# A change to a kernel

A Trainium2 kernel in Tile. Each change is traced through the code before it is run; then its result is given, and at the end why.

## The inputs

From the reference program:

~~~python
D_MODEL = 2048
BATCH = 1
SEQ = 256
DEPTH = 1
GRID_W = 64
N_MEM = 256
NA_HEADS = 8
NA_HEAD_DIM = 128
NA_MAX_ROWS = 8
NA_COLS = 16
RET_HEADS = 8
RET_QK_DIM = 128
RET_V_DIM = 256
RET_CHUNK = 128
ROPE_BASE = 10000.0
XA_HEADS = 4
XA_HEAD_DIM = 256
D_FF = 4 * D_MODEL
N_BRANCH = 3
EPS = 1e-6
NA_W = NA_HEADS * NA_HEAD_DIM
RET_QK_W = RET_HEADS * RET_QK_DIM
RET_V_W = RET_HEADS * RET_V_DIM
XA_W = XA_HEADS * XA_HEAD_DIM
IN_SPLITS = (NA_W, NA_W, NA_W, RET_QK_W, RET_QK_W, RET_V_W, RET_V_W, XA_W, D_MODEL, D_MODEL, D_MODEL)
D_IN = sum(IN_SPLITS)
kernel_name = 'hybrid_na_retention_memxattn_encoder'
_drawn_inputs = setup_inputs
def setup_inputs(seed: int = 0) -> dict:
    key = jax.random.key(seed)
    ks = jax.random.split(key, 24)
    f32 = jnp.float32
    def nrm(k, shape, scale):
        return jax.random.normal(k, shape, f32) * scale
    def gain(k, shape):
        return 1.0 + 0.02 * jax.random.normal(k, shape, f32)
    e = 5.0 + np.arange(RET_HEADS, dtype=np.float32)
    base_logit = jnp.asarray(np.log(np.power(2.0, e) - 1.0).astype(np.float32))
    return {
        'x': nrm(ks[0], (BATCH, SEQ, D_MODEL), 1.0),
        'mem': nrm(ks[1], (BATCH, N_MEM, D_MODEL), 1.0),
        'norm_mix_g': gain(ks[2], (DEPTH, D_MODEL)),
        'w_in': nrm(ks[3], (DEPTH, D_MODEL, D_IN), D_MODEL ** -0.5),
        'na_q_norm_g': gain(ks[4], (DEPTH, NA_HEAD_DIM)),
        'na_k_norm_g': gain(ks[5], (DEPTH, NA_HEAD_DIM)),
        'na_rpb': nrm(ks[6], (DEPTH, NA_HEADS, 2 * NA_MAX_ROWS - 1, 2 * NA_COLS - 1), 0.02),
        'ret_decay_logit_fwd': base_logit[None] + nrm(ks[7], (DEPTH, RET_HEADS), 0.01),
        'ret_decay_logit_bwd': base_logit[None] + nrm(ks[8], (DEPTH, RET_HEADS), 0.01),
        'ret_gn_g': gain(ks[9], (DEPTH, RET_V_W)),
        'mem_norm_g': gain(ks[10], (DEPTH, D_MODEL)),
        'w_mem_kv': nrm(ks[11], (DEPTH, D_MODEL, 2 * XA_W), D_MODEL ** -0.5),
        'xa_q_norm_g': gain(ks[12], (DEPTH, XA_HEAD_DIM)),
        'xa_k_norm_g': gain(ks[13], (DEPTH, XA_HEAD_DIM)),
        'w_br_na': nrm(ks[14], (DEPTH, NA_W, D_MODEL), NA_W ** -0.5),
        'w_br_ret': nrm(ks[15], (DEPTH, RET_V_W, D_MODEL), RET_V_W ** -0.5),
        'w_br_mem': nrm(ks[16], (DEPTH, XA_W, D_MODEL), XA_W ** -0.5),
        'w_out': nrm(ks[17], (DEPTH, D_MODEL, D_MODEL), D_MODEL ** -0.5),
        'norm_ffn_g': gain(ks[18], (DEPTH, D_MODEL)),
        'w_ff1': nrm(ks[19], (DEPTH, D_MODEL, D_FF), D_MODEL ** -0.5),
        'w_ff2': nrm(ks[20], (DEPTH, D_FF, D_MODEL), D_FF ** -0.5),
    }
def setup_inputs(seed=0):
    import zlib
    import numpy as np
    out = dict(_drawn_inputs(seed))
    spreads = {}
    factors = {'norm_mix_g': 3.82,
     'na_q_norm_g': 113.234,
     'na_k_norm_g': 35.403,
     'na_rpb': 200.0,
     'ret_gn_g': 22.584,
     'mem_norm_g': 21.984,
     'xa_q_norm_g': 21.981,
     'xa_k_norm_g': 8.0,
     'norm_ffn_g': 12.071}
    for name, (base, spread) in spreads.items():
        noise = np.random.default_rng([zlib.crc32(name.encode()), seed]).standard_normal(out[name].shape)
        drawn = base * np.exp(spread * noise) if base else spread * noise
        out[name] = __import__('jax').numpy.asarray(drawn.astype(out[name].dtype))
    for name, factor in factors.items():
        out[name] = (out[name] * factor).astype(out[name].dtype)
    return out
~~~

## The kernel

This version passes the check below. Parts that the changes do not touch are left out, as marked.

~~~python
import math
from contextlib import ExitStack
import numpy as np
from numpy.lib.stride_tricks import sliding_window_view
import concourse.bass as bass
import concourse.tile as tile
from concourse import mybir
from concourse.masks import make_identity
from concourse._compat import with_exitstack
F32 = mybir.dt.float32
F32R = mybir.dt.float32r
AF = mybir.ActivationFunctionType
ALU = mybir.AluOpType
AX = mybir.AxisListType
P = 128
D = 2048
S = 256
NT = S // P
KT = D // P
CW = 512
UK = 2
# ... lines 22 to 24 left out
RET_H, RET_QK, RET_V = 8, 128, 256
XA_H, XA_D = 4, 256
EPS = 1e-6
GAINS = [("g_mix", KT), ("g_ffn", KT), ("g_mem", KT), ("g_gn", KT), ("ret_logits", 2 * RET_H),
         ("gq", 1), ("gk", 1), ("gxq", 2), ("gxk", 2)]
TABLES = [("mask", S), ("cos", NT * 64), ("sin", NT * 64), ("dist_f", 3 * P), ("dist_b", 3 * P)]
class Task:
    def __init__(self, gen, after=()):
        self.gen = gen
        self.after = list(after)
        self.done = False
# ... lines 36 to 38 left out
    def step(self, now):
        try:
            want = next(self.gen)
        except StopIteration:
            self.done = True
            return
        self.want, delay = want if want is not None else (None, 1)
        self.not_before = now + delay
@with_exitstack
def encoder_layer(ctx: ExitStack, tc: tile.TileContext, a, out):
    nc = tc.nc
    const = ctx.enter_context(tc.tile_pool(name="const", bufs=1))
    wp = ctx.enter_context(tc.tile_pool(name="wp", bufs=4))
# ... lines 52 to 57 stand in the diff
    f = lambda t: t.bitcast(F32)
    def load_pack(name, parts, after=None):
        t = const.tile([P, sum(w for _, w in parts)], F32, name=f"c_{name}")
        if after is not None:
            nc.vector.tensor_copy(t[:, 0:1], after)
        nc.scalar.dma_start(t, a[name])
        c, views = 0, {}
# ... lines 65 to 68 left out
    cst = load_pack("gains", GAINS)
# ... lines 70 to 72 left out
    def split(hi, lo, src, scale=None):
        if scale is None:
            nc.scalar.activation(hi, src, AF.Copy)
            nc.vector.tensor_tensor(lo, src, f(hi), op=ALU.subtract)
        else:
            nc.scalar.activation(hi, src, AF.Copy, scale=scale)
            nc.vector.scalar_tensor_tensor(lo, src, scale, f(hi), op0=ALU.mult, op1=ALU.subtract)
    def mm3(o, lh, ll, rh, rl, start, stop):
        nc.tensor.matmul(o, lhsT=lh, rhs=rh, start=start, stop=False)
        nc.tensor.matmul(o, lhsT=lh, rhs=rl, start=False, stop=False)
        nc.tensor.matmul(o, lhsT=ll, rhs=rh, start=False, stop=stop)
    def t2(name, dt=F32):
        return wk.tile([P, NT, S], dt, name=name, tag="t2")
    def t2f(name):
        return t2(name).rearrange("p t s -> p (t s)")
# ... lines 88 to 94 stand in the diff
        def quads(self, i):
# ... lines 96 to 101 stand in the diff
    neg_half = const.tile([P, 8], F32, name="neg_half")
    nc.vector.memset(neg_half, -0.5)
    def rsqrt_mean(ss, n, count, dst=None):
        u = st.tile([P, 8], F32, name="rs_u")
        y0 = st.tile([P, 8], F32, name="rs_y0")
        t = st.tile([P, 8], F32, name="rs_t")
        y = st.tile([P, 8], F32, name="rs_y") if dst is None else dst
        nc.gpsimd.tensor_scalar(u[:, :n], ss, 1.0 / count, EPS, op0=ALU.mult, op1=ALU.add)
        nc.gpsimd.tensor_tensor(y0[:, :n], u[:, :n], neg_half[:, :n], op=ALU.pow)
        nc.vector.tensor_tensor(t[:, :n], y0[:, :n], y0[:, :n], op=ALU.mult)
        nc.vector.tensor_tensor(t[:, :n], t[:, :n], u[:, :n], op=ALU.mult)
# ... lines 113 to 115 left out
    hT = Lhs("hT")
    r_x = const.tile([P, 8], F32, name="r_x")
    r_m = const.tile([P, 8], F32, name="r_m")
    def load_T(src, k0, n=UK):
        xt = t2("xt_in")
        for j in range(0, UK, n):
            nc.sync.dma_start(xt[:, j:j + n, :], src[:, k0 + j:k0 + j + n, :])
        return xt
# ... lines 124 to 126 left out
    def stats_task(src, dst):
# ... lines 128 to 140 left out
        s2 = st.tile([P, NT], F32, name="s2")
        nc.vector.tensor_reduce(s2, ss, axis=AX.X, op=ALU.add)
        rsqrt_mean(s2, NT, D, dst)
    tasks = []
    def spawn(gen, after=()):
        t = Task(gen, after)
        tasks.append(t)
        return t
# ... lines 149 to 160 left out
    units = []
    def flat(t):
        return t.rearrange("p k c -> p (k c)")
    def by_k(t, halves):
        return (flat(t).rearrange("p (b k c) -> p k b c", b=2, k=UK) if halves
                else t.rearrange("p k (b c) -> p k b c", b=2))
    def chunk(w, x, nkt, done, to=None, halves=False):
        nu = nkt // UK
        state = {"halves": halves}
        for u in range(nu):
            (units if to is None else to).append((w, u, x, u * UK, u == 0, u == nu - 1, done, state))
    class Product:
        def __init__(self, mm, acts):
            self.mm, self.acts = mm, acts
# ... lines 175 to 179 left out
    def issue(i):
# ... lines 181 to 183 left out
        raw = wp.tile([P, UK * CW], F32, name="raw", bufs=5)
# ... lines 185 to 192 left out
    def split_w(raw):
        hi = wp.tile([P, UK, CW], F32R, name="w_hi")
        lo = wp.tile([P, UK, CW], F32R, name="w_lo")
        split(flat(hi), flat(lo), raw)
        return hi, lo
    def do_split(i):
# ... lines 199 to 202 left out
        raw = raws.pop(i)
        hi = wp.tile([P, UK, CW], F32R, name="w_hi")
        lo = wp.tile([P, UK, CW], F32R, name="w_lo")
# ... lines 206 to 208 left out
    def do_mm(i):
# ... lines 210 to 212 left out
        _, _, x, k0, first, last, done, state = units[i]
        if first:
            state["acc"] = [ps_m.tile([P, CW], F32, name=f"acc{t}") for t in range(NT)]
        hi, lo = (by_k(t, state["halves"]) for t in splits.pop(i))
# ... lines 217 to 223 left out
    ident = const.tile([P, P], F32, name="ident")
    def transposes(src, blocks):
        pt = ps_t.tile([P, 4, P], F32, name="pt")
        for j, b in enumerate(blocks):
            nc.tensor.transpose(pt[:, j, :], src[:, b * P:(b + 1) * P], ident)
        return pt
    def new_T(name):
        return [quad(f"{name}_{x}") for x in ("hi", "lo")]
    def normed_T(acc, r, width, gains, dstT):
        nh = CW // width
        raw = []
# ... lines 235 to 238 left out
        def go():
# ... lines 240 to 260 left out
            for t in range(NT):
                pt = transposes(raw[t], range(4))
# ... lines 263 to 268 left out
    def new_v():
        return [quad(f"v_{x}").rearrange("p a s -> p (a s)").rearrange("p (t c) -> p t c", t=NT)
                for x in ("hi", "lo")]
    def evac_v(acc, r, v):
        for t in range(NT):
            split(v[0][:, t, :], v[1][:, t, :], acc[t], r[:, t:t + 1])
    def transposed_split(e):
        pt = ps_t.tile([P, 2, S], F32, name="pt")
# ... lines 277 to 286 left out
        nc.scalar.activation(e, src, AF.Exp, bias=nm, accum_out=sm)
# ... lines 288 to 290 left out
    na_env = {}
    def na_head(h, qkT, j, v, hv, oT):
# ... lines 293 to 297 left out
        s = ps_s.tile([P, NT, S], F32, name="ps")
# ... lines 299 to 311 left out
        o = ps_s.tile([P, NT, S], F32, name="ps")
# ... lines 313 to 316 left out
    def xa_head(h, qT, kT, v, j, oT):
        yield "ps", 2
        s = ps_s.tile([P, NT, S], F32, name="ps")
        for qt in range(NT):
            q = slice(qt * P, (qt + 1) * P)
            for dt in range(2):
                mm3(s[:, qt, :], qT[0][:, 2 * j + dt, q], qT[1][:, 2 * j + dt, q],
                    kT[0][:, 2 * j + dt, :], kT[1][:, 2 * j + dt, :], dt == 0, dt == 1)
        ee = t2("e_exp")
        for qt in range(NT):
            m = st.tile([P, 1], F32, name="m")
            nc.vector.tensor_reduce(m, s[:, qt, :], axis=AX.X, op=ALU.max)
            softmax_rows(ee[:, qt, :], s[:, qt, :], m)
        yield "pt", 3
        pT = transposed_split(ee)
        yield "ps", 2
        o = ps_s.tile([P, NT, S], F32, name="ps")
        for dt in range(2):
            c = slice(j * XA_D + dt * P, j * XA_D + (dt + 1) * P)
            for kt in range(NT):
                mm3(o[:, dt, :], v[0][:, kt, c], v[1][:, kt, c], pT[0][:, kt, :], pT[1][:, kt, :],
# ... lines 338 to 345 stand in the diff
        V.scalar_tensor_tensor(ax, x, -1.0, x, op0=ALU.mult, op1=ALU.max)
        nc.scalar.activation(z, ax, AF.Exp, scale=-1.0)
        V.tensor_scalar(p_, z, 2.0, None, op0=ALU.add)
        V.reciprocal(p_, p_)
        V.tensor_tensor(s_, z, p_, op=ALU.mult)
        V.tensor_tensor(q, s_, s_, op=ALU.mult)
        V.tensor_scalar(p_, q, 1.0 / 19.0, None, op0=ALU.mult)
        yield
        for c in (17, 15, 13, 11, 9, 7, 5, 3):
            V.scalar_tensor_tensor(p_, p_, 1.0 / c, q, op0=ALU.add, op1=ALU.mult)
# ... lines 356 to 377 stand in the diff
            bv = b.rearrange("p (n x d) -> p n x d", x=2, d=64)
            sb4 = sin.unsqueeze(1).broadcast_to([P, 4, 64])
            nc.vector.scalar_tensor_tensor(
                q.rearrange("p (n d) -> p n d", d=64), acc[t].rearrange("p (n d) -> p n d", d=64),
                rt, cos.unsqueeze(1).broadcast_to([P, 8, 64]), op0=ALU.mult, op1=ALU.mult)
            nc.vector.scalar_tensor_tensor(bv[:, :, 0, :], av[:, :, 1, :], rt, sb4, op0=ALU.mult, op1=ALU.mult)
            nc.vector.scalar_tensor_tensor(bv[:, :, 1, :], av[:, :, 0, :], rt, sb4, op0=ALU.mult, op1=ALU.mult)
# ... lines 385 to 397 stand in the diff
        s = ps_s.tile([P, NT, S], F32, name="ps")
        for kt in range(NT):
            k = slice(kt * P, (kt + 1) * P)
            mm3(s[:, kt, :], qkT[0][:, 2 + j, k], qkT[1][:, 2 + j, k], qkT[0][:, j, :], qkT[1][:, j, :], True, True)
        pr = t2("pr")
        for kt in range(NT):
            nc.vector.tensor_tensor(pr[:, kt, :], s[:, kt, :], Fd[h][:, P * (1 - kt):P * (1 - kt) + S], op=ALU.mult)
        prT = [t2(f"prT_{x}", F32R) for x in ("hi", "lo")]
        split(prT[0], prT[1], pr)
        yield "ps", 2
        o = ps_s.tile([P, NT, S], F32, name="ps")
# ... lines 409 to 426 left out
        pt = ps_t.tile([P, 2, S], F32, name="pt")
# ... lines 428 to 433 left out
    def w_chunk(name, c):
        return a[name][c]
    def consts_task():
        make_identity(nc, ident)
        nc.vector.tensor_scalar_mul(cst["gq"], cst["gq"], NA_D ** -0.5)
        nc.vector.tensor_scalar_mul(cst["gxq"], cst["gxq"], XA_D ** -0.5)
# ... lines 440 to 443 left out
    spawn(consts_task())
    spawn(stats_task(a["x"], r_x))
    memT = Lhs("memT")
    def mem_task():
        xt = []
        for k in range(0, KT + 2 * UK, UK):
            if k < KT:
                xt.append(load_T(a["memT"], k))
            if k >= 2 * UK:
                split_T(memT, xt.pop(0), cst["g_mem"], k - 2 * UK)
# ... lines 454 to 464 stand in the diff
            T = new_T("na_qkT")
            st_g["T"].append(T)
            st_g["tasks"].append(spawn(normed_T(acc, r_x, NA_D, [
                (slice(0, 2), cst["gq"][:, 0:1]), (slice(2, 4), cst["gk"][:, 0:1])], T)))
# ... lines 469 to 516 stand in the diff
                        for t in range(NT):
                            yield "pt", 2 - t
# ... lines 519 to 557 stand in the diff
                k = 8 * half + 2 * b
                xn = t2("xn")
                for t in range(NT):
                    nc.scalar.activation(xn[:, t, :], env["x1", k // 4][:, t, (k % 4) * P:(k % 4 + 2) * P], AF.Copy,
                                         scale=r2[:, t:t + 1])
                yield "pt", 1
                pt = ps_t.tile([P, 2, S], F32, name="pt")
                for t in range(NT):
                    for j in range(2):
                        nc.tensor.transpose(pt[:, j, t * P:(t + 1) * P], xn[:, t, j * P:(j + 1) * P], ident)
                yy = t2("h2y")
# ... lines 569 to 586 stand in the diff
            for t in range(NT):
                nc.vector.tensor_tensor(x1[:, t, :], acc[t], x1[:, t, :], op=ALU.add)
            def go():
                for t in range(NT):
                    junk = t2f("junk")
                    nc.scalar.activation(junk, x1[:, t, :], AF.Square, accum_out=ss2[:, t, c:c + 1])
                if c == 3:
                    s = st.tile([P, NT], F32, name="s2")
                    nc.vector.tensor_reduce(s, ss2, axis=AX.X, op=ALU.add)
                    rsqrt_mean(s, NT, D, r2)
                for jj in range(2):
                    yield "pt", 2 - jj
                    pt = ps_t.tile([P, 2, S], F32, name="pt")
                    for t in range(NT):
                        for j in range(2):
                            k = 4 * c + 2 * jj + j
                            nc.tensor.transpose(pt[:, j, t * P:(t + 1) * P], x1[:, t, (k % 4) * P:(k % 4 + 1) * P], ident)
                    for j in range(2):
                        k = 4 * c + 2 * jj + j
                        split(*env["h2T"].at(k), pt[:, j, :], cst["g_ffn"][:, k:k + 1])
                if c == 3:
                    spawn(forms_task())
# ... lines 609 to 614 left out
    def ff1_units(c):
        return [a["w_ff1"][2 * c:2 * c + 2, k // 2, :, k % 2 * CW:(k % 2 + 1) * CW].rearrange("b p x -> p b x")
                for k in range(KT // UK)]
    for c in range(2):
        def done_f1(acc, c=c):
# ... lines 620 to 624 left out
            def go():
                for t in range(NT):
                    nc.scalar.activation(ys[t], ys[t], AF.Square)
                for t in range(NT):
                    yield "pt", 1
                    put_f(0, c, t, ys[t], ps_t.tile([P, 4, P], F32, name="pt"))
# ... lines 631 to 633 left out
    for p in range(NPAIR):
        for c in range(4):
            def done_f2(acc, c=c, p=p):
                x1 = env["x1", c]
                for t in range(NT):
                    last = p == NPAIR - 1
                    n = 2 if last and c == 3 and t == NT - 1 else 1
                    for b in range(n):
                        bs = slice(b * CW // n, (b + 1) * CW // n)
                        nc.vector.tensor_tensor(x1[:, t, bs], acc[t][:, bs], x1[:, t, bs], op=ALU.add)
                        if last:
# ... lines 645 to 760 stand in the diff
                n = (i + 1) * (16 - LAG) // len(sv) - i * (16 - LAG) // len(sv)
            elif i < EARLY:
                n = (i + 1) * LAG // EARLY - i * LAG // EARLY
            else:
                j, m = i - EARLY, len(sv) - EARLY
                r = 16 - LAG - (5 if p == NPAIR - 1 else 0)
                n = (j + 1) * r // m - j * r // m
            for _ in range(n):
                units.append(ff2.pop(0))
# ... lines 770 to 776 stand in the diff
            do_split(i)
    for i in range(n_units):
        issue(i + LOADS)
        do_split(i + SPLITS)
        for j in range(i, min(i + LEAD + 1, n_units)):
            if isinstance(units[j], Product):
                for lead, fn in units[j].acts:
                    if lead == j - i:
                        fn()
        if i == 20:
            spawn(stats_task(a["mem"], r_m))
        if i == 28:
            spawn(mem_task())
        if i == 100:
            spawn(decay_task())
        if i == u_out - 4:
            for c in range(4):
# ... lines 794 to 799 stand in the diff
    i = n_units
    while tasks:
        run_tasks(i)
        i += 1
def _cols():
    na_w, rq_w, rv_w, xa_w = NA_H * NA_D, RET_H * RET_QK, RET_H * RET_V, XA_H * XA_D
# ... lines 806 to 808 left out
    def add(s, n):
# ... lines 810 to 839 left out
def kernel(**inputs):
# ... lines 841 to 845 left out
    half = RET_QK // 2
    inv = np.power(f32(10000.0), -np.arange(half, dtype=f32) / f32(half))
    ang = np.arange(S, dtype=f32)[:, None] * inv[None, :]
    tok = lambda t: np.ascontiguousarray(t.reshape(NT, P, -1).transpose(1, 0, 2))
    colT = lambda t: np.ascontiguousarray(t.reshape(-1, P).T)
    xT = lambda t: np.ascontiguousarray(t.T.reshape(KT, P, S).transpose(1, 0, 2))
# ... lines 852 to 865 left out
        "w_mem_kv": _tiles(v["w_mem_kv"][0][:, _mem_cols()]),
        "w_br_na": _tiles(v["w_br_na"][0]), "w_br_mem": _tiles(v["w_br_mem"][0]),
        "w_br_ret": _tiles(v["w_br_ret"][0]), "w_out": _tiles(v["w_out"][0]),
# ... lines 869 to 890 left out
~~~

## The check

Each version is built for the chip and then run in the instruction-level simulator with its race detector on. The run must end, and the outputs must be finite and agree with the reference within bounds. A version can fail by a data race, a semaphore race, a deadlock, NaN or inf, wrong values, a read of memory that it has not written, or a refusal by the build. The simulator fills memory that was never written with NaN and refuses most reads of bytes that still belong to an earlier tile. Tile gives a tile its slot at its first write; tiles of one tag take their slots in the order in which the code first writes them, while other ready work may be reordered; a deadlock over slots is found when the kernel is built.

## Change 1, to the kernel above

~~~diff
--- before.py
+++ after.py
@@ -52,6 +52,7 @@
     qp = ctx.enter_context(tc.tile_pool(name="qp", bufs=30))
     wk = ctx.enter_context(tc.tile_pool(name="wk", bufs=12))
     st = ctx.enter_context(tc.tile_pool(name="st", bufs=4))
+    dram = ctx.enter_context(tc.tile_pool(name="dram", bufs=1, space=bass.MemoryType.DRAM))
     ps_m = ctx.enter_context(tc.tile_pool(name="ps_m", bufs=2, space=bass.MemoryType.PSUM))
     ps_t = ctx.enter_context(tc.tile_pool(name="ps_t", bufs=2, space=bass.MemoryType.PSUM))
     ps_s = ctx.enter_context(tc.tile_pool(name="ps_s", bufs=2, space=bass.MemoryType.PSUM))
@@ -88,7 +89,17 @@
     def quad(name, dt=F32R):
         return qp.tile([P, 4, S], dt, name=name, tag="quad")
     def quad_f(name):
-        return quad(name, F32).rearrange("p a s -> p (a s)").rearrange("p (t c) -> p t c", t=NT)
+        return by_tok(quad(name, F32))
+    def spill(t, name):
+        d = dram.tile([P, 4 * S], t.dtype, name=f"d_{name}")
+        nc.sync.dma_start(d, t if len(t.shape) == 2 else t.rearrange("p a s -> p (a s)"))
+        return d
+    def fetch(d, name):
+        t = quad(name, d.dtype)
+        nc.sync.dma_start(t.rearrange("p a s -> p (a s)"), d)
+        return t
+    def by_tok(t):
+        return t.rearrange("p a s -> p (a s)").rearrange("p (t c) -> p t c", t=NT)
     class Lhs:
         def __init__(self, name):
             self.name, self.q = name, {}
@@ -96,6 +107,11 @@
             if i not in self.q:
                 self.q[i] = [quad(f"{self.name}{i}_{x}") for x in ("hi", "lo")]
             return self.q[i]
+        def away(self, i):
+            self.q[i] = [spill(t, f"{self.name}{i}_{x}") for t, x in zip(self.q[i], ("hi", "lo"))]
+        def back(self):
+            for i in sorted(self.q):
+                self.q[i] = [fetch(d, f"{self.name}{i}_{x}") for d, x in zip(self.q[i], ("hi", "lo"))]
         def at(self, k, n=None, tok=slice(None)):
             ks = k % 4 if n is None else slice(k % 4, k % 4 + n)
             return [t[:, ks, tok] for t in self.quads(k // 4)]
@@ -338,8 +354,8 @@
                     kt == 0, kt == NT - 1)
         split(*oT.at(2 * h, 2), o)
     def decay_task():
-        Fd = na_env["Fd"] = {}
-        x, e1, e2 = cst["ret_logits"], cst["dist_f"], cst["dist_b"]
+        na_env["Fd"] = {}
+        x = cst["ret_logits"]
         n = 2 * RET_H
         ax, z, s_, q, p_, lg = (const.tile([P, n], F32, name=f"lg{i}") for i in range(6))
         V = nc.vector
@@ -356,22 +372,22 @@
         V.scalar_tensor_tensor(p_, p_, 1.0, s_, op0=ALU.add, op1=ALU.mult)
         V.tensor_scalar(lg, x, 0.0, None, op0=ALU.min)
         V.scalar_tensor_tensor(lg, p_, -2.0, lg, op0=ALU.mult, op1=ALU.add)
-        yield
-        for h in range(RET_H):
+        na_env["lg"] = lg
+    def decay_factors(g):
+        lg, Fd, V = na_env["lg"], na_env["Fd"], nc.vector
+        e1, e2 = cst["dist_f"], cst["dist_b"]
+        Fq = quad("Fd", F32).rearrange("p a s -> p (a s)")
+        for h in (2 * g, 2 * g + 1):
             t = t2f("junk")[:, :3 * P]
-            if h % 2 == 0:
-                Fq = quad("Fd", F32).rearrange("p a s -> p (a s)")
             Fd[h] = Fq[:, (h % 2) * 3 * P:(h % 2 + 1) * 3 * P]
             V.tensor_scalar_mul(t, e1, lg[:, h:h + 1])
             V.scalar_tensor_tensor(t, e2, lg[:, RET_H + h:RET_H + h + 1], t, op0=ALU.mult, op1=ALU.add)
             nc.scalar.activation(t, t, AF.Exp)
             V.tensor_scalar_mul(Fd[h], t, RET_QK ** -0.5)
-            yield
-    def ret_qk(acc, dstT):
-        rot = []
+    def ret_qk(acc, q2):
         for t in range(NT):
             rt = r_x[:, t:t + 1]
-            q = t2f("qrot")
+            q = q2[:, t, :]
             b = t2f("junk")
             cos, sin = cst["cos"][:, t], cst["sin"][:, t]
             av = acc[t].rearrange("p (n x d) -> p n x d", x=2, d=64)
@@ -385,13 +401,21 @@
             qv = q.rearrange("p (n x d) -> p n x d", x=2, d=64)
             nc.vector.tensor_tensor(qv[:, :, 0, :], qv[:, :, 0, :], bv[:, :, 0, :], op=ALU.subtract)
             nc.vector.tensor_tensor(qv[:, :, 1, :], qv[:, :, 1, :], bv[:, :, 1, :], op=ALU.add)
-            rot.append(q)
-        def go():
-            for t in range(NT):
-                yield "pt", 2 - t
-                pt = transposes(rot[t], range(4))
-                split(dstT[0][:, :, t * P:(t + 1) * P], dstT[1][:, :, t * P:(t + 1) * P], pt)
-        return go()
+    ret_dram = {}
+    def ret_group(g):
+        q2 = by_tok(fetch(ret_dram["q", g], "ret_q"))
+        v = [by_tok(fetch(d, f"ret_v_{x}")) for d, x in zip(ret_dram["v", g], ("hi", "lo"))]
+        gs = by_tok(fetch(ret_dram["g", g], "ret_gs"))
+        yield None, 4
+        decay_factors(g)
+        T = new_T("ret_qkT")
+        for t in range(NT):
+            yield "pt", 1
+            pt = transposes(q2[:, t, :], range(4))
+            split(T[0][:, :, t * P:(t + 1) * P], T[1][:, :, t * P:(t + 1) * P], pt)
+        heads = [spawn(ret_head(2 * g + j, j, T, v, gs, env["oT_ret"])) for j in range(2)]
+        if g + 1 < 4:
+            spawn(ret_group(g + 1), heads[:1])
     def ret_head(h, j, qkT, v, gs, oT):
         Fd = na_env["Fd"]
         yield "ps", 2
@@ -454,11 +478,9 @@
             yield
     NPAIR = DFF // (2 * CW)
     env = {n: Lhs(n) for n in ["oT_na", "oT_mem", "oT_ret", "mT", "h2T"] + [f"fT{p}" for p in range(NPAIR)]}
-    wi = [0]
-    def win():
-        c = wi[0]
-        wi[0] += 1
+    def win(c):
         return w_chunk("w_in", c)
+    na_tasks = []
     for g in range(2):
         st_g = {"tasks": [], "T": []}
         def done_qk(acc, st_g=st_g):
@@ -469,48 +491,268 @@
         def done_v(acc, st_g=st_g, g=g):
             v = new_v()
             evac_v(acc, r_x, v)
-            for hh in range(4):
-                spawn(na_head(4 * g + hh, st_g["T"][hh // 2], hh % 2, v, hh, env["oT_na"]),
-                      [st_g["tasks"][hh // 2]])
-        chunk(win(), hT, KT, done_qk)
-        chunk(win(), hT, KT, done_qk)
-        chunk(win(), hT, KT, done_v)
+            heads = [spawn(na_head(4 * g + hh, st_g["T"][hh // 2], hh % 2, v, hh, env["oT_na"]),
+                           [st_g["tasks"][hh // 2]]) for hh in range(4)]
+            spawn(put_away("oT_na", g), heads)
+        chunk(win(3 * g), hT, KT, done_qk)
+        chunk(win(3 * g + 1), hT, KT, done_qk)
+        chunk(win(3 * g + 2), hT, KT, done_v)
+    def put_away(name, i):
+        yield None, 2
+        env[name].away(i)
+    xa = [{}, {}]
     for g in range(2):
-        st_g = {}
-        def done_k(acc, st_g=st_g):
+        def done_k(acc, st_g=xa[g]):
             st_g["k"] = new_T("xa_kT")
             st_g["tk"] = spawn(normed_T(acc, r_m, XA_D, [
                 (slice(dt, 4, 2), cst["gxk"][:, dt:dt + 1]) for dt in range(2)], st_g["k"]))
-        def done_v(acc, st_g=st_g):
+        def done_v(acc, st_g=xa[g]):
             st_g["v"] = new_v()
             evac_v(acc, r_m, st_g["v"])
-        def done_q(acc, st_g=st_g, g=g):
+        chunk(w_chunk("w_mem_kv", 2 * g), memT, KT, done_k)
+        chunk(w_chunk("w_mem_kv", 2 * g + 1), memT, KT, done_v)
+    for g in range(2):
+        def done_q(acc, st_g=xa[g], g=g):
             st_g["q"] = new_T("xa_qT")
             tq = spawn(normed_T(acc, r_x, XA_D, [
                 (slice(dt, 4, 2), cst["gxq"][:, dt:dt + 1]) for dt in range(2)], st_g["q"]))
-            for j in range(2):
-                spawn(xa_head(2 * g + j, st_g["q"], st_g["k"], st_g["v"], j, env["oT_mem"]), [tq, st_g["tk"]])
-        chunk(w_chunk("w_mem_kv", 2 * g), memT, KT, done_k)
-        chunk(w_chunk("w_mem_kv", 2 * g + 1), memT, KT, done_v)
-        chunk(win(), hT, KT, done_q)
+            heads = [spawn(xa_head(2 * g + j, st_g["q"], st_g["k"], st_g["v"], j, env["oT_mem"]), [tq, st_g["tk"]])
+                     for j in range(2)]
+            spawn(put_away("oT_mem", g), heads)
+        chunk(win(6 + g), hT, KT, done_q)
+    ring, bank = {}, {}
+    def open_rings():
+        for n in ("b1", "b2"):
+            ring[n] = [quad(f"{n}_{i}", F32).rearrange("p a s -> p (a s)") for i in range(2)]
+    def open_banks():
+        for n, pool, kw in (("X", ps_s, dict(name="ps")), ("M3", ps_s, dict(name="ps")), ("M5", ps_t, dict(name="pt")),
+                            ("M7", ps_t, dict(name="pt")), ("M6", ps_m, dict(name="acc0")),
+                            ("M4", ps_m, dict(name="acc1"))):
+            bank[n] = pool.tile([P, CW], F32, **kw)
+    L_SPLIT, L_LOAD, LEAD = 3, 5, 14
+    def seven(w1, w2, left, halves, r, finish, out_units):
+        V = nc.vector
+        e = {}
+        NK = 4
+        def land(t, src, eng=nc.sync, **kw):
+            eng.dma_start(t.rearrange("p (b c) -> p b c", b=2) if len(src.shape) == 3 else t, src, **kw)
+        def raw_load(key, src):
+            e[key] = wp.tile([P, UK * CW], F32, name="raw", bufs=5)
+            land(e[key], src)
+        def ring_load(n, k, src):
+            if not ring:
+                open_rings()
+            land(ring[n][k % 2], src)
+        def ring_add(n, k, src):
+            land(ring[n][k % 2], src, nc.gpsimd, accum_op=ALU.add)
+        def do(key, raw, add=None):
+            if add is not None:
+                V.tensor_tensor(raw, raw, add, op=ALU.add)
+            e[key] = split_w(raw)
+        def product(b, form, k, hl, start, stop):
+            hi, lo = (by_k(t, halves) for t in hl)
+            for j in range(UK):
+                mm3(bank[b].rearrange("p (b c) -> p b c", b=2), *left(form, UK * k + j), hi[:, j], lo[:, j],
+                    start and j == 0, stop and j == UK - 1)
+        def plus(o, b, x, t):
+            if r is None:
+                V.tensor_tensor(o, bank[b], x, op=ALU.add)
+            else:
+                V.scalar_tensor_tensor(o, bank[b], r[:, t:t + 1], x, op0=ALU.mult, op1=ALU.add)
+        def m1(k):
+            def mm():
+                if not bank:
+                    open_banks()
+                product("X", "A11", k, e.pop(("s1", k)), k == 0, k == NK - 1)
+                if k == NK - 1:
+                    e["m1"] = t2f("m1")
+                    nc.scalar.activation(e["m1"], bank["X"], AF.Copy, **({} if r is None else {"scale": r[:, 0:1]}))
+            return Product(mm, [(L_LOAD, lambda: raw_load(("r1", k), w1[k])),
+                                (L_SPLIT, lambda: do(("s1", k), e.pop(("r1", k))))])
+        def m2(k):
+            def mm():
+                product("X", "A12", k, e.pop(("s2", k)), k == 0, k == NK - 1)
+                if k == NK - 1:
+                    e["c11"] = e["m1"]
+                    plus(e["c11"], "X", e["m1"], 0)
+            return Product(mm, [(L_LOAD, lambda: raw_load(("r21", k), w1[NK + k])),
+                                (L_SPLIT, lambda: do(("s2", k), e[("r21", k)]))])
+        def m3(k):
+            def mm():
+                product("M3", "S4", k, e.pop(("s3", k)), k == 0, k == NK - 1)
+            return Product(mm, [(8, lambda: ring_load("b2", k, w2[NK + k])),
+                                (L_SPLIT, lambda: do(("s3", k), ring["b2"][k % 2]))])
+        def m5(k):
+            def mm():
+                product("M5", "S1", k, e.pop(("s5", k)), k == 0, k == NK - 1)
+            return Product(mm, [(LEAD, lambda: ring_load("b1", k, w1[k])),
+                                (LEAD - 3, lambda: ring_add("b1", k, w2[k])),
+                                (L_SPLIT, lambda: do(("s5", k), ring["b1"][k % 2]))])
+        def m6(k):
+            def pre():
+                do(("s6", k), ring["b1"][k % 2], ring["b2"][k % 2])
+                ring_add("b2", k, w2[k])
+            def mm():
+                product("M6", "S2", k, e.pop(("s6", k)), k == 0, k == NK - 1)
+                if k == NK - 1:
+                    e["u2"] = t2f("u2")
+                    V.tensor_tensor(e["u2"], bank["M6"], e["m1"], op=ALU.subtract)
+                    e["c12"] = t2f("c12")
+                    V.tensor_tensor(e["c12"], bank["M5"], e["u2"], op=ALU.add)
+                    V.tensor_tensor(e["c12"], bank["M3"], e["c12"], op=ALU.add)
+            return Product(mm, [(L_SPLIT, pre)])
+        def m4(k):
+            def mm():
+                product("M4", "A22", k, e.pop(("s4", k)), k == 0, k == NK - 1)
+            return Product(mm, [(L_SPLIT, lambda: do(("s4", k), ring["b1"][k % 2], e.pop(("r21", k))))])
+        def m7(k):
+            def mm():
+                product("M7", "S3", k, e.pop(("s7", k)), k == 0, k == NK - 1)
+                if k == NK - 1:
+                    u3 = e["u2"]
+                    V.tensor_tensor(u3, u3, bank["M7"], op=ALU.subtract)
+                    e["c22"] = t2f("c22")
+                    V.tensor_tensor(e["c22"], bank["M5"], u3, op=ALU.add)
+                    plus(u3, "M4", u3, 1)
+                    e["c21"] = u3
+                    spawn(finish(e))
+            return Product(mm, [(L_SPLIT, lambda: do(("s7", k), ring["b2"][k % 2]))])
+        out_units += [m1(k) for k in range(NK)]
+        for k in range(NK):
+            out_units += [m3(k), m5(k)] + ([m7(k - 1)] if k else []) + [m6(k), m2(k), m4(k)]
+        out_units.append(m7(NK - 1))
+    RESULTS = (("c11", 1.0, 0, 0), ("c12", 1.0, 1, 0), ("c22", -1.0, 1, 1), ("c21", 1.0, 0, 1))
+    forms = {}
+    def new_forms(names):
+        for n in names:
+            forms[n] = [quad(f"f_{n}_{x}").rearrange("p a s -> p (a s)").rearrange("p (k s) -> p k s", s=P)
+                        for x in ("hi", "lo")]
+    def put_form(n, k, src):
+        split(*[t[:, k:k + 2, :] for t in forms[n]], src)
+    def sums(k, y):
+        a11, a21 = (y[0][:, :, t * P:(t + 1) * P] for t in range(NT))
+        a12, a22 = (y[1][:, :, t * P:(t + 1) * P] for t in range(NT))
+        s12, s34 = (t2(n).rearrange("p a s -> p (a s)").rearrange("p (f k s) -> p f k s", f=2, k=2)
+                    for n in ("s12", "s34"))
+        for o, x0, x1, op in ((s12[:, 0], a22, a21, ALU.subtract), (s12[:, 1], a11, s12[:, 0], ALU.subtract),
+                              (s34[:, 0], a11, a21, ALU.add), (s34[:, 1], a12, s12[:, 1], ALU.subtract)):
+            nc.vector.tensor_tensor(o, x0, x1, op=op)
+        for n, x in (("S1", s12[:, 0]), ("S2", s12[:, 1]), ("S3", s34[:, 0]), ("S4", s34[:, 1])):
+            put_form(n, k, x)
+    def x_forms_task():
+        new_forms(("S1", "S2", "S3", "S4"))
+        R = const.tile([P, S], F32, name="r_rows")
+        yield "pt", 1
+        pt = ps_t.tile([P, S], F32, name="pt")
+        for t in range(NT):
+            b = t2f("junk")[:, :P]
+            nc.vector.tensor_copy(b, r_x[:, t:t + 1].broadcast_to([P, P]))
+            nc.tensor.transpose(pt[:, t * P:(t + 1) * P], b, ident)
+        nc.scalar.activation(R, pt, AF.Copy)
+        y = [load_T(a["xT"], 8 * half) for half in range(2)]
+        for b in range(4):
+            yield None, 1
+            ahead = [load_T(a["xT"], 8 * half + 2 * b + 2) for half in range(2)] if b < 3 else None
+            for half in range(2):
+                for j in range(UK):
+                    k = 8 * half + 2 * b + j
+                    nc.vector.scalar_tensor_tensor(y[half][:, j, :], y[half][:, j, :], cst["g_mix"][:, k:k + 1], R,
+                                                   op0=ALU.mult, op1=ALU.mult)
+            yield
+            sums(2 * b, y)
+            y = ahead
+    def x_left(form, k):
+        if form in forms:
+            return [t[:, k, :] for t in forms[form]]
+        t = int(form[1]) - 1
+        return hT.at(k + (8 if form[2] == "2" else 0), tok=slice(t * P, (t + 1) * P))
+    gate_dram = {}
+    def put_gate(key, sg):
+        yield None, 2
+        gate_dram[key] = spill(sg, "sg")
+    def gate_pair(key, c, ci, to):
+        def finish(e):
+            sgs = [quad("sg", F32) for _ in range(2)]
+            for n, sign, ch, t in RESULTS:
+                nc.scalar.activation(by_tok(sgs[ch])[:, t, :], e[n], AF.Sigmoid, scale=sign)
+                if n == "c12":
+                    yield None, 2
+            for i in range(2):
+                yield None, 2
+                gate_dram[key, c + i] = spill(sgs[i], f"sg_{key}{c + i}")
+        seven(win(ci), win(ci + 1), x_left, False, r_x, finish, to)
+    def gate_plain(key, c, ci):
+        def done_gate(acc):
+            sg = quad("sg", F32)
+            for t in range(NT):
+                nc.scalar.activation(by_tok(sg)[:, t, :], acc[t], AF.Sigmoid, scale=r_x[:, t:t + 1])
+            spawn(put_gate((key, c), sg))
+        chunk(win(ci), hT, KT, done_gate)
+    def ret_chunks(g, to):
+        def put(key, ts, x=""):
+            yield None, 3
+            ds = [spill(t, f"ret_{key}{g}_{i}") for i, t in enumerate(ts)]
+            ret_dram[key, g] = ds if len(ds) > 1 else ds[0]
+        def done_qk(acc):
+            q2 = quad("ret_q", F32)
+            ret_qk(acc, by_tok(q2))
+            spawn(put("q", [q2]))
+        def done_v(acc):
+            v = [quad(f"ret_v_{x}") for x in ("hi", "lo")]
+            evac_v(acc, r_x, [by_tok(t) for t in v])
+            spawn(put("v", v))
+        def done_g(acc):
+            gq = quad("ret_gs", F32)
+            gs = by_tok(gq)
+            for t in range(NT):
+                nc.scalar.activation(gs[:, t, :], acc[t], AF.Sigmoid, scale=r_x[:, t:t + 1])
+                nc.vector.scalar_tensor_tensor(gs[:, t, :], acc[t], r_x[:, t:t + 1], gs[:, t, :],
+                                               op0=ALU.mult, op1=ALU.mult)
+            spawn(put("g", [gq]))
+        for i, done in enumerate((done_qk, done_v, done_g)):
+            chunk(win(16 + 3 * g + i), hT, KT, done, to)
+    hooks = {}
+    def at(i, fn):
+        hooks.setdefault(i, []).append(fn)
+    at(len(units) - 16, lambda: spawn(x_forms_task()))
+    ret = []
+    for g in range(4):
+        ret_chunks(g, ret)
+    units.extend(ret[:16])
+    ret = ret[16:]
+    sv = []
+    for key, c, ci in (("w_br_na", 0, 8), ("w_br_na", 2, 10), ("w_br_mem", 0, 12), ("w_br_mem", 2, 14),
+                       ("w_br_ret", 0, 28)):
+        gate_pair(key, c, ci, sv)
+    n = len(ret)
+    for i, x in enumerate(sv):
+        units.append(x)
+        for _ in range((i + 1) * n // len(sv) - i * n // len(sv)):
+            units.append(ret.pop(0))
+    def end_of_seven():
+        ring.clear()
+        bank.clear()
+    at(len(units) + 1, end_of_seven)
+    at(len(units) + 3, lambda: spawn(ret_group(0)))
+    for i in range(2):
+        gate_plain("w_br_ret", 2 + i, 30 + i)
     def branch(wname, oT_key, nkt, first, last):
+        at(len(units) - 8, lambda: env[oT_key].back()) if oT_key != "oT_ret" else None
         for c in range(4):
             gate = {}
-            def done_gate(acc, gate=gate):
-                sg = quad_f("sg")
-                for t in range(NT):
-                    nc.scalar.activation(sg[:, t, :], acc[t], AF.Sigmoid, scale=r_x[:, t:t + 1])
-                gate["sg"] = sg
+            def fetch_gate(gate=gate, c=c):
+                gate["sg"] = by_tok(fetch(gate_dram[wname, c], "sg"))
             def done_br(acc, gate=gate, c=c):
+                sg = gate["sg"]
                 if first:
                     env["merged", c] = quad_f("merged")
                 m = env["merged", c]
                 for t in range(NT):
                     if first:
-                        nc.vector.tensor_tensor(m[:, t, :], acc[t], gate["sg"][:, t, :], op=ALU.mult)
+                        nc.vector.tensor_tensor(m[:, t, :], acc[t], sg[:, t, :], op=ALU.mult)
                     else:
                         tmp = t2f("junk")
-                        nc.vector.tensor_tensor(tmp, acc[t], gate["sg"][:, t, :], op=ALU.mult)
+                        nc.vector.tensor_tensor(tmp, acc[t], sg[:, t, :], op=ALU.mult)
                         nc.vector.tensor_tensor(m[:, t, :], m[:, t, :], tmp, op=ALU.add)
                 if last:
                     def go():
@@ -519,39 +761,15 @@
                             pt = transposes(m[:, t, :], range(4))
                             split(*env["mT"].at(4 * c, 4, slice(t * P, (t + 1) * P)), pt)
                     spawn(go())
-            chunk(win(), hT, KT, done_gate)
+            at(len(units) - 1, fetch_gate)
             chunk(w_chunk(wname, c), env[oT_key], nkt, done_br)
     branch("w_br_na", "oT_na", 8, True, False)
     branch("w_br_mem", "oT_mem", 8, False, False)
-    for g in range(4):
-        st_g = {}
-        def done_qk(acc, st_g=st_g):
-            st_g["T"] = new_T("ret_qkT")
-            st_g["t"] = spawn(ret_qk(acc, st_g["T"]))
-        def done_v(acc, st_g=st_g):
-            st_g["v"] = new_v()
-            evac_v(acc, r_x, st_g["v"])
-        def done_g(acc, st_g=st_g, g=g):
-            gs = quad_f("gs")
-            for t in range(NT):
-                nc.scalar.activation(gs[:, t, :], acc[t], AF.Sigmoid, scale=r_x[:, t:t + 1])
-                nc.vector.scalar_tensor_tensor(gs[:, t, :], acc[t], r_x[:, t:t + 1], gs[:, t, :],
-                                               op0=ALU.mult, op1=ALU.mult)
-            for j in range(2):
-                spawn(ret_head(2 * g + j, j, st_g["T"], st_g["v"], gs, env["oT_ret"]), [st_g["t"]])
-        chunk(win(), hT, KT, done_qk)
-        chunk(win(), hT, KT, done_v)
-        chunk(win(), hT, KT, done_g)
     branch("w_br_ret", "oT_ret", 16, False, True)
     ss2 = const.tile([P, NT, 4], F32, name="ss2")
     r2 = const.tile([P, 8], F32, name="r2")
-    forms = {}
     def forms_task():
-        for n in ("A11", "A12", "A22", "S1", "S2", "S3", "S4"):
-            forms[n] = [quad(f"h2_{n}_{x}").rearrange("p a s -> p (a s)").rearrange("p (k s) -> p k s", s=P)
-                        for x in ("hi", "lo")]
-        def put(n, k, src):
-            split(*[t[:, k:k + 2, :] for t in forms[n]], src)
+        new_forms(("A11", "A12", "A22", "S1", "S2", "S3", "S4"))
         for b in range(4):
             y = []
             for half in range(2):
@@ -569,18 +787,9 @@
                 for j in range(2):
                     nc.scalar.activation(yy[:, j, :], pt[:, j, :], AF.Copy, scale=cst["g_ffn"][:, k + j:k + j + 1])
                 y.append(yy)
-            a11, a21 = (y[0][:, :, t * P:(t + 1) * P] for t in range(NT))
-            a12, a22 = (y[1][:, :, t * P:(t + 1) * P] for t in range(NT))
-            for n, x in (("A11", a11), ("A12", a12), ("A22", a22)):
-                put(n, 2 * b, x)
-            s12, s34 = (t2(n).rearrange("p a s -> p (a s)").rearrange("p (f k s) -> p f k s", f=2, k=2)
-                        for n in ("s12", "s34"))
-            V = nc.vector
-            for o, x0, x1, op in ((s12[:, 0], a22, a21, ALU.subtract), (s12[:, 1], a11, s12[:, 0], ALU.subtract),
-                                  (s34[:, 0], a11, a21, ALU.add), (s34[:, 1], a12, s12[:, 1], ALU.subtract)):
-                V.tensor_tensor(o, x0, x1, op=op)
-            for n, x in (("S1", s12[:, 0]), ("S2", s12[:, 1]), ("S3", s34[:, 0]), ("S4", s34[:, 1])):
-                put(n, 2 * b, x)
+            for n, half, t in (("A11", 0, 0), ("A12", 1, 0), ("A22", 1, 1)):
+                put_form(n, 2 * b, y[half][:, :, t * P:(t + 1) * P])
+            sums(2 * b, y)
     for c in range(4):
         def done_o(acc, c=c):
             x1 = env["x1", c]
@@ -645,116 +854,22 @@
                             nc.sync.dma_start(out[t * P:(t + 1) * P, c * CW + bs.start:c * CW + bs.stop],
                                               x1[:, t, bs])
             chunk([a["w_ff2"][p // 2 * 4 + c, p % 2 * 4 + u] for u in range(4)], env[f"fT{p}"], 8, done_f2, ff2)
-    ring, bank = {}, {}
-    def open_rings():
-        for n in ("b1", "b2"):
-            ring[n] = [quad(f"{n}_{i}", F32).rearrange("p a s -> p (a s)") for i in range(2)]
-    def open_banks():
-        for n, pool, kw in (("X", ps_s, dict(name="ps")), ("M3", ps_s, dict(name="ps")), ("M5", ps_t, dict(name="pt")),
-                            ("M7", ps_t, dict(name="pt")), ("M6", ps_m, dict(name="acc0")),
-                            ("M4", ps_m, dict(name="acc1"))):
-            bank[n] = pool.tile([P, CW], F32, **kw)
-    def product(b, form, k, hl, start, stop):
-        hi, lo = (by_k(t, True) for t in hl)
-        ah, al = forms[form]
-        for j in range(UK):
-            mm3(bank[b].rearrange("p (b c) -> p b c", b=2), ah[:, UK * k + j, :], al[:, UK * k + j, :],
-                hi[:, j], lo[:, j],
-                start and j == 0, stop and j == UK - 1)
-    L_SPLIT, L_LOAD, LEAD = 3, 5, 14
-    def seven(p, out_units):
-        w1, w2 = ff1_units(2 * p), ff1_units(2 * p + 1)
-        V = nc.vector
-        e = {}
-        NK = 4
-        def raw_load(key, src):
-            e[key] = wp.tile([P, UK * CW], F32, name="raw", bufs=5)
-            nc.sync.dma_start(e[key].rearrange("p (b c) -> p b c", b=2), src)
-        def ring_load(n, k, src):
-            if not ring:
-                open_rings()
-            nc.sync.dma_start(ring[n][k % 2].rearrange("p (b c) -> p b c", b=2), src)
-        def ring_add(n, k, src):
-            nc.gpsimd.dma_start(ring[n][k % 2].rearrange("p (b c) -> p b c", b=2), src, accum_op=ALU.add)
-        def do(key, raw, add=None):
-            if add is not None:
-                V.tensor_tensor(raw, raw, add, op=ALU.add)
-            e[key] = split_w(raw)
-        def m1(k):
-            def mm():
-                if not bank:
-                    open_banks()
-                product("X", "A11", k, e.pop(("s1", k)), k == 0, k == NK - 1)
-                if k == NK - 1:
-                    e["m1"] = t2f("m1")
-                    nc.scalar.activation(e["m1"], bank["X"], AF.Copy)
-            return Product(mm, [(L_LOAD, lambda: raw_load(("r1", k), w1[k])),
-                                (L_SPLIT, lambda: do(("s1", k), e.pop(("r1", k))))])
-        def m2(k):
-            def mm():
-                product("X", "A12", k, e.pop(("s2", k)), k == 0, k == NK - 1)
-                if k == NK - 1:
-                    y = e["c11"] = e["m1"]
-                    V.tensor_tensor(y, bank["X"], y, op=ALU.add)
-            return Product(mm, [(L_LOAD, lambda: raw_load(("r21", k), w1[NK + k])),
-                                (L_SPLIT, lambda: do(("s2", k), e[("r21", k)]))])
-        def m3(k):
-            def mm():
-                product("M3", "S4", k, e.pop(("s3", k)), k == 0, k == NK - 1)
-            return Product(mm, [(8, lambda: ring_load("b2", k, w2[NK + k])),
-                                (L_SPLIT, lambda: do(("s3", k), ring["b2"][k % 2]))])
-        def m5(k):
-            def mm():
-                product("M5", "S1", k, e.pop(("s5", k)), k == 0, k == NK - 1)
-            return Product(mm, [(LEAD, lambda: ring_load("b1", k, w1[k])),
-                                (LEAD - 3, lambda: ring_add("b1", k, w2[k])),
-                                (L_SPLIT, lambda: do(("s5", k), ring["b1"][k % 2]))])
-        def m6(k):
-            def pre():
-                do(("s6", k), ring["b1"][k % 2], ring["b2"][k % 2])
-                ring_add("b2", k, w2[k])
-            def mm():
-                product("M6", "S2", k, e.pop(("s6", k)), k == 0, k == NK - 1)
-                if k == NK - 1:
-                    e["u2"] = t2f("u2")
-                    V.tensor_tensor(e["u2"], bank["M6"], e["m1"], op=ALU.subtract)
-                    e["c12"] = t2f("c12")
-                    V.tensor_tensor(e["c12"], bank["M5"], e["u2"], op=ALU.add)
-                    V.tensor_tensor(e["c12"], bank["M3"], e["c12"], op=ALU.add)
-            return Product(mm, [(L_SPLIT, pre)])
-        def m4(k):
-            def mm():
-                product("M4", "A22", k, e.pop(("s4", k)), k == 0, k == NK - 1)
-            return Product(mm, [(L_SPLIT, lambda: do(("s4", k), ring["b1"][k % 2], e.pop(("r21", k))))])
-        def m7(k):
-            def mm():
-                product("M7", "S3", k, e.pop(("s7", k)), k == 0, k == NK - 1)
-                if k == NK - 1:
-                    u3 = e["u2"]
-                    V.tensor_tensor(u3, u3, bank["M7"], op=ALU.subtract)
-                    e["c22"] = t2f("c22")
-                    V.tensor_tensor(e["c22"], bank["M5"], u3, op=ALU.add)
-                    V.tensor_tensor(u3, bank["M4"], u3, op=ALU.add)
-                    e["c21"] = u3
-                    spawn(out_task())
-            return Product(mm, [(L_SPLIT, lambda: do(("s7", k), ring["b2"][k % 2]))])
-        def out_task():
-            for n, scale in (("c11", 1.0), ("c12", 1.0), ("c22", -1.0), ("c21", 1.0)):
-                nc.scalar.activation(e[n], e[n], AF.Relu, scale=scale)
+    def ff1_pair(p, to):
+        def finish(e):
+            for n, sign, c, t in RESULTS:
+                nc.scalar.activation(e[n], e[n], AF.Relu, scale=sign)
                 nc.scalar.activation(e[n], e[n], AF.Square)
                 if n == "c12":
                     yield None, 2
-            for n, c, t, b in (("c11", 0, 0, "M6"), ("c12", 1, 0, "M3"), ("c22", 1, 1, "M5"), ("c21", 0, 1, "M7")):
+            for (n, sign, c, t), b in zip(RESULTS, ("M6", "M3", "M5", "M7")):
                 put_f(p, c, t, e[n], bank[b].rearrange("p (j s) -> p j s", j=4))
                 yield None, 1
-        out_units += [m1(k) for k in range(NK)]
-        for k in range(NK):
-            out_units += [m3(k), m5(k)] + ([m7(k - 1)] if k else []) + [m6(k), m2(k), m4(k)]
-        out_units.append(m7(NK - 1))
+        seven(ff1_units(2 * p), ff1_units(2 * p + 1), lambda form, k: [t[:, k, :] for t in forms[form]], True, None,
+              finish, to)
     LAG, EARLY = 3, 9
     for p in range(1, NPAIR):
         sv = []
-        seven(p, sv)
+        ff1_pair(p, sv)
         for i, x in enumerate(sv):
             units.append(x)
             if p == 1:
@@ -770,7 +885,7 @@
     units.extend(ff2)
     LOADS, SPLITS = 4, 2
     n_units = len(units)
-    u_out = next(i for i, u in enumerate(units) if u[2] is env["mT"])
+    u_out = next(i for i, u in enumerate(units) if not isinstance(u, Product) and u[2] is env["mT"])
     for i in range(LOADS):
         issue(i)
         if i < SPLITS:
@@ -794,6 +909,8 @@
                 env["x1", c] = quad_f("x1")
                 nc.gpsimd.dma_start(env["x1", c],
                                     a["x"][:, c * CW:(c + 1) * CW].rearrange("(t p) d -> p t d", p=P))
+        for fn in hooks.get(i, []):
+            fn()
         do_mm(i)
         units_done.append(i)
         run_tasks(i)
~~~

### Trace

1. Hunks in order.
   - `dram`: a DRAM pool, `bufs=1`.
   - `spill`/`fetch`/`by_tok`: sync-queue DMAs between quads (tag "quad", 30 slots of 4 KiB) and DRAM tiles `d_{name}`.
   - `Lhs.away`/`back`: both halves of each quad pair go out and return.
   - `decay_task`/`decay_factors`: `Fd` is built per group of two heads.
   - `ret_qk`/`ret_group`: the rotation writes into a quad that is spilled; a task fetches it, transposes it and starts the heads.
   - `win(c)`, `put_away`, `xa`: explicit chunk indices, and spills of oT_na and oT_mem.
   - `seven`, `sums`, `x_forms_task`, `gate_pair`, `gate_plain`: the seven-product scheme now also serves the gates, over banks X, M3 to M7.
   - `ret_chunks`, `hooks`, `branch`: unit order, with hooks run before `do_mm(i)`.
   - `forms_task`, `ff1_pair`, `u_out`: the feed-forward part is adapted to the shared helpers.

2. Chunk indices. The old counter gave neighbourhood 0 to 5, cross-attention q 6 and 7, na gates 8 to 11, mem gates 12 to 15, retention 16 to 27, ret gates 28 to 31. The new calls are `win(3 * g)` to `win(3 * g + 2)`, `win(6 + g)`, pairs at 8, 10, 12, 14 and 28, `16 + 3 * g + i`, and plain gates at `30 + i`. They are the same columns, so nothing is misread here.

3. Does the seven-product algebra still hold with `r`? `sums` makes S1 = a22 − a21 (rows a21, a22 are tokens 128 to 255), S2 = a11 − S1, S3 = a11 + a21 and S4 = a12 − S2, as the removed lines did. `x_forms_task` multiplies x by `g_mix` and by `R`, the transposed broadcast of `r_x`, so the S forms carry r. The A forms come from `hT`, whose other consumers scale by `r_x` at evacuation or later. `plus` and the `m1` copy apply r to X (column 0) and M4 (column 1) only. M3, M5, M6 and M7 use S forms and get no extra factor. The pairing is consistent.

4. `x_left` for "A12": `t = int("1") - 1 = 0`, k offset 8. For "A22": t = 1, offset 8. For "A11": t = 0, offset 0. With `UK * k + j` running 0 to 7, the index reaches 15, the last of KT = 16. Bounds hold. Weight units `w1[NK + k]` run 4 to 7 of a chunk of KT / UK = 8 units, also in bounds.

5. `land` for the gates: `src` is a chunk's unit, loaded flat when its shape has two dimensions, and `by_k(t, False)` then views the [P, UK, CW] split tile as k-major. Ring tiles are F32 (`quad(f"{n}_{i}", F32)`), and the accumulating DMA goes out on `nc.gpsimd`, where the DMA page of the Trainium skill places accumulate. The two `ring_add` destinations are written earlier by `ring_load` or read by `do`, and Tile tracks those tile accesses. No dtype change occurs in these transfers as far as the printed lines show.

6. Which dtypes does the new spill path carry? `spill` writes
   `d = dram.tile([P, 4 * S], t.dtype, name=f"d_{name}")`
   `nc.sync.dma_start(d, t if len(t.shape) == 2 else ...)`
   and `fetch` writes
   `t = quad(name, d.dtype)`
   `nc.sync.dma_start(t.rearrange(...), d)`.
   The dtype follows the source tile. For `ret_q`, `ret_gs` and `sg` the source is `quad(..., F32)`, so F32 goes to F32 and there is no cast.

7. For `Lhs` the source comes from `[quad(f"{self.name}{i}_{x}") for x in ("hi", "lo")]`, with the default `def quad(name, dt=F32R)`. The pair is F32R. `away` therefore makes an F32R DRAM tile and issues an F32R to F32R DMA on `nc.sync`. Is equal dtype on both sides enough? The DMA page of the Trainium skill says it is not: a float32r source is read as float32, so any float32r destination counts as a cast, and a casting DMA is only for the GpSimd software path. The same page says this restriction is enforced when the kernel is built.

8. Is there a bitcast that escapes this? The helper `f = lambda t: t.bitcast(F32)` exists, but neither `spill` nor `fetch` calls it; `t.rearrange("p a s -> p (a s)")` changes only the shape. The destination `d` has `t.dtype`, namely F32R. In the printed code the DMA destinations that existed before (`raw`, the rings, `xt_in`, `x1`, the packs, `out`) are F32, and the F32R tiles are filled by `split`. So the passing code gives no printed instance of this transfer.

9. Is the call reached? `done_v` of the first `w_in` group does `spawn(put_away("oT_na", g), heads)`. That task yields once and then calls `env[name].away(i)`. Heads 0 to 3 write oT_na, whose entry 0 is in `self.q` by then. The call is made while the program is traced, early in the unit loop, irrespective of any later schedule. The next instances are `put_away("oT_mem", g)`, `put("v", v)` with `v = [quad(f"ret_v_{x}") ...]` in F32R, and each `fetch` of those.

10. Remaining places: DRAM tags. `bufs=1`, and the name acts as the tag: six live `lg{i}` tiles sit together in `const` with `bufs=1`. `gate_pair` uses `sg_{key}{c + i}`, all distinct. `put_gate` uses plain "sg", so `gate_dram["w_br_ret", 2]` and `["w_br_ret", 3]` share one tag, `d_sg`.

11. Can the quads close a cycle? The c = 2 fetch itself needs one free quad, and it does not read the c = 3 tile. A stuck cycle would need the 30 quads to be exhausted before that fetch. The peak depends on partly unseen code, so this stays a possible deadlock over slots, found only when scheduling happens, after tracing.

12. Order of `open_banks` and `end_of_seven`: the banks are held during the gate products, while retention chunks also need `acc0`, `acc1`. M6 takes one slot of `acc0` and M4 one of `acc1`, leaving one each of the two. `ret_group` uses "ps" and "pt" only after `end_of_seven`, at `len(units) + 3` against `+ 1`; `ff1_pair` then reopens the banks. `x_forms_task` is spawned 16 units before the gates and takes its "pt" before M5 and M7 open, as far as its yields show. No certain fault appears here.

13. `u_out` now skips `Product` units, which have no index 2; that repair is needed, since the products stand before the `mT` units, and it is present.

14. Weighing. The algebra, indices and bank handling close. The demand on 30 quads is only a possible hang and would surface after tracing. The F32R spill on `nc.sync` in `Lhs.away` is met on every build, at the first `put_away("oT_na", 0)`, while instructions are still being recorded. The forecast is a refusal by the build over a casting DMA on a hardware-descriptor queue.

Verdict before the run: the build refuses it (chance of passing: 12 in 100).

### Result

The version was refused by the build.

~~~text
ValueError: only gpsimd can initiate dmas that cast (dtypes that differ, or float32r to float32r), but attempted to cast in_=AP(tensor=Tile(name='oT_na0_hi_1053', shape=VecI64([128, 4, 256]), dtype=dt.float32r, base_partition=0, manual_sbuf_range=None, manual_base_name=None, donated_from=None), offset=0, ap=[[1024, 128], [1, 1024]], const_val=None, runtime_checks=(), dep_tracking_offset=None) to out=AP(tensor=Tile(name='d_oT_na0_hi_1423', shape=VecI64([128, 1024]), dtype=dt.float32r, base_partition=0, manual_sbuf_range=None, manual_base_name=None, donated_from=None), offset=0, ap=[[1024, 128], [1, 1024]], const_val=None, runtime_checks=(), dep_tracking_offset=None)
  line 41, in step: want = next(self.gen)
  line 502, in put_away: env[name].away(i)
  line 111, in away: self.q[i] = [spill(t, f"{self.name}{i}_{x}") for t, x in zip(self.q[i], ("hi", "lo"))]
  line 95, in spill: nc.sync.dma_start(d, t if len(t.shape) == 2 else t.rearrange("p a s -> p (a s)"))
~~~

## Trying a fix

Steps 7 to 9 found it: the message's `oT_na0_hi_1053` and `d_oT_na0_hi_1423`, both `dt.float32r`, are the source and destination of `spill` under `put_away`, issued on `nc.sync`. A repair must put F32R copies on `nc.gpsimd`, in `fetch` too, which would fail alike for `Lhs.back` and `ret_v`.

~~~diff
--- before.py
+++ after.py
@@ -93,9 +93,11 @@
     def spill(t, name):
         d = dram.tile([P, 4 * S], t.dtype, name=f"d_{name}")
-        nc.sync.dma_start(d, t if len(t.shape) == 2 else t.rearrange("p a s -> p (a s)"))
+        eng = nc.gpsimd if t.dtype == F32R else nc.sync
+        eng.dma_start(d, t if len(t.shape) == 2 else t.rearrange("p a s -> p (a s)"))
         return d
     def fetch(d, name):
         t = quad(name, d.dtype)
-        nc.sync.dma_start(t.rearrange("p a s -> p (a s)"), d)
+        eng = nc.gpsimd if t.dtype == F32R else nc.sync
+        eng.dma_start(t.rearrange("p a s -> p (a s)"), d)
         return t
     def by_tok(t):
~~~

Every F32R spill and fetch now leaves from the queue that the message names as allowed, and the fetched quads are still written as F32R for the matmuls. The halves already hold F32R values, so the repeated conversion should keep them. F32 copies stay on `nc.sync`. The patch adds no tile. What remains is what the refusal hid: the demand on 30 quads may still deadlock, which is the main risk. Chance of passing: 62 in 100.

The patched version read memory that it had not written, or went out of bounds.

~~~text
RuntimeError: Attempt to read data for sbuf tensor oT_ret3_hi_8397 (id: 1626) accessed memory that's potentially conflicting with
  - ret_v_lo_7764 (line 90, id: 1507)
~~~

### A second try, on top of the first

The run shows the first fault gone and one that it hid. The message says that a read of `oT_ret3_hi_8397` touched bytes of `ret_v_lo_7764`, so that part of the tile was unwritten. Quad 3 holds k 12 to 15, which `ret_head` 6 and 7 write. `ret_group(0)` is spawned at `len(units) + 3`; the last `w_br_ret` operands of the first chunk are read about 52 units later: 16 plain-gate, 16 + 16 branch and 7 more, less 3. In that span four groups must each yield 4, transpose twice and run a head before the next, through `spawn(ret_group(g + 1), heads[:1])`. No line orders the matmuls after these tasks, so the chain is likely still open. The repair can finish it before the first `w_br_ret` unit. More overlap of groups would cost quads.

~~~diff
--- before.py
+++ after.py
@@ -768,4 +768,9 @@
     branch("w_br_na", "oT_na", 8, True, False)
     branch("w_br_mem", "oT_mem", 8, False, False)
+    def settle(now=len(units)):
+        while tasks:
+            run_tasks(now)
+            now += 1
+    at(len(units), settle)
     branch("w_br_ret", "oT_ret", 16, False, True)
     ss2 = const.tile([P, NT, 4], F32, name="ss2")
~~~

Hooks run before `do_mm(i)`, so every retention head has recorded its writes before the first `w_br_ret` matmul, and Tile then orders the reads. The loop is the kernel's own closing loop, and no open task waits for a later unit. No tile is added. Risks are state kept in the left-out `run_tasks`, the order of quads, which could now deadlock at 30 slots, and value errors not yet reached. The located cause outweighs them. Chance of passing: 70 in 100.

The patched version passed the check.

The run confirms that the read of unwritten `oT_ret` bytes is gone; the patched version was not run on a chip. The patch cures the fault: the writes of all eight heads are recorded first. `while tasks` drains other open tasks too, and gives up mixing late retention work with `w_br_ret` units. The unit span recounts; that the tasks were still open was a guess at the left-out `run_tasks`, which the run bears out, since the added loop does nothing when `tasks` is empty. The first try's "must" is too strong: the refusal concerns float32r operands, and a copy between F32 views of both tiles has none. The `back()` hooks for `oT_na` and `oT_mem` likewise rely on pacing after `put_away`.

## Why change 1 failed

The rule that decides the first fault is in the message: a DMA from float32r to float32r counts as a cast, and only GpSimd may issue it. The Trainium skill's DMA page gives the same rule. Before the change the printed DMAs filled F32 tiles, and the printed F32R tiles were filled on chip by `split`, so no printed line met it.

The second fault has another rule. Tile orders a read after the writes that the code has recorded before it, so a task that fills an operand must have run before the matmul that reads it is recorded. A unit count is no such order. The removed lines put the retention `win()` chunks directly before their branch, with both heads of a group spawned in its `done_g` and no chain from group to group. The change joined the groups through `heads[:1]` and left only plain gates and two branches for all of them.

On a chip. The build refuses this version, so no program exists and nothing reaches a chip.

On a chip. The build refuses this version, so no program exists and nothing reaches a chip.

The trace in hindsight. The forecast of a refusal was right, and steps 6 to 9 decided it. Step 12 is false in "16 units before the gates": the hook is set at `len(units) - 16`, and `units.extend(ret[:16])` follows before the gate products, so the task is spawned 32 units before the first of them. Step 9 leaves `put_away("oT_na", 1)` out of its "next instances", which does not touch the forecast. Step 12's "No certain fault appears here" compared the start of `ret_group` with `end_of_seven`, and no step asked whether the chain ends before `w_br_ret` reads `oT_ret`; that was the fault which the refusal hid. The deadlock over slots in step 11 did not arise: the patched version passes. Steps 5, 8, 11 and 12 leaned on left-out lines.

To carry over. When a change adds a DMA that copies an existing tile, check the dtype that the tile really carries, defaults included: float32r to float32r on a queue other than GpSimd is refused as a cast, even though both sides match. When it also moves the producers of an operand into chained tasks, check that each write of the chain is recorded before the read of its bytes.
